# A change to a kernel

A Trainium2 kernel in raw Bass. Each change is traced through the code before it is run; then its result is given, and at the end why.

## The inputs

From the reference program:

~~~python
D_MODEL = 1024
BATCH = 1
SEQ = 1024
DEPTH = 2
DEC_BATCH = 8
DEC_SEQ = 8
PAST_LEN = 1024
PAGE_SIZE = 128
HEAD_DIM = 64
BLK = 128
DILATED = ((128, 1), (512, 4), (2048, 16))
N_DIL = len(DILATED)
H_A = D_MODEL // (2 * HEAD_DIM)
D_A = H_A * HEAD_DIM
QKV_A = N_DIL * 3 * D_A
D_B = D_MODEL // 2
GROUP_CH = 16
G_B = D_B // GROUP_CH
N_STATE = 64
H_C = D_MODEL // HEAD_DIM
KV_C = H_C // 4
WIN_C = 128
D_FF = 4 * D_MODEL
D_PLE = 256
N_AB = (DEPTH + 1) // 2
N_C = DEPTH // 2
RMS_EPS = 1e-6
NEG_INF = -1e30
kernel_name = 'hybrid_dilated_s5_sinkswa_decoder_step'
~~~

## The kernel

This version passes the check below. Parts that the changes do not touch are left out, as marked.

~~~python
from contextlib import ExitStack, contextmanager
import concourse.bass as bass
from concourse import mybir
from concourse.alu_op_type import AluOpType as ALU
F32 = mybir.dt.float32
F32R = mybir.dt.float32r
ACT = mybir.ActivationFunctionType
AX = mybir.AxisListType.X
P = 128
D_MODEL = 1024
KC = D_MODEL // P
HEAD_DIM = 64
N_STATE = 64
H_A = 8
H_C = 16
NB, NS = 8, 8
SAMPLE = NB * NS
SEQ = 1024
# ... lines 19 to 29 left out
ROW = 528
GAINS = ("pre_mix", "post_mix", "pre_ffn", "post_ffn", "ple")
SK = 128 + 3 * SAMPLE + 512 + 512
# ... lines 33 to 52 left out
class Count:
    def __init__(self, sem):
        self.sem, self.base, self.extra = sem, 0, 0
    @property
    def at(self):
        return self.base + self.extra
    def add(self, n=1):
        self.extra += n
        return self.at
@contextmanager
def turns(eng, n, per):
# ... lines 64 to 68 left out
    for c, k in per.items():
        assert c.extra == k, (c.sem, c.extra, k)
        c.base, c.extra = start[c] + n * k, 0
def build(nc, a):
    x_keep = nc.dram_tensor("x_keep", (P, KC, T), F32).ap()
    og = nc.dram_tensor("og", (3, SEQ, ROW), F32).ap()
# ... lines 75 to 84 left out
    mix = nc.dram_tensor("mix", (SEQ, 512), F32).ap()
    ys_turn = nc.dram_tensor("ys_turn", (NB, NS * 512), F32).ap()
    with ExitStack() as ctx:
        def region(name, cols, *stages):
            made = []
            for stage in stages:
                with ExitStack() as s:
                    for n, c, dt in stage:
                        made.append(s.enter_context(nc.sbuf_tensor(n, [P, c], dt)))
                    assert sum(c for _, c, _ in stage) <= cols, (name, stage)
            whole = ctx.enter_context(nc.sbuf_tensor(name, [P, cols], F32))
            return whole, *made
        def sb(name, cols, dt=F32):
            return ctx.enter_context(nc.sbuf_tensor(name, [P, cols], dt))
        def sem(name):
            return ctx.enter_context(nc.semaphore(name))
        w_raw = sb("w_raw", SLOT)
        w_hi = [sb(f"w_hi{i}", SLOT, F32R) for i in range(2)]
        w_lo = [sb(f"w_lo{i}", SLOT, F32R) for i in range(2)]
        ident, mean, mask, param = sb("ident", P), sb("mean", P), sb("mask", 3 * P), sb("param", N_PARAM)
# ... lines 105 to 118 stand in the diff
             ("sx", 4 * ST * NB, F32)],
            [("ktc_sb", 2048, F32), ("cm_sb", NB * SKC, F32), ("vc_in", 2048, F32)])
        (_, hid_hi0, hid_hi1, hid_lo0, hid_lo1, gate_hi, xd, v_sb, sc, ep, bc, bb, _, xt012, mix_in, ca, ub,
         kc_sb, vc_sb, qc_st, on_c) = region(
# ... lines 123 to 126 left out
            [("v_sb", 9 * 512, F32), ("sc", N_VEC * ST, F32), ("ep", 5 * 9 * ST, F32),
             ("bc", 4 * ST * 16 + 32, F32), ("bb", 2 * ST * 16, F32)],
            [("e2", 9 * 512 + 1296, F32), ("xt012", 3 * 1024, F32)],
            [("mix_in", 4096, F32)],
# ... lines 131 to 151 stand in the diff
        kt_sb = (kt_sb0, kt_sb1)
        psum = ctx.enter_context(nc.psum_tensor("psum", [P, 8, 512], F32))
        raw_in, hi_made, split, slot_done = sem("raw_in"), sem("hi_made"), sem("split"), sem("slot_done")
        full, free = sem("full"), (sem("free0"), sem("free1"))
        const_in = sem("const_in")
        x_half, x_in, x_out, x_made = sem("x_half"), sem("x_in"), sem("x_out"), sem("x_made")
        sq_made, sq_used, sums_read, inv_made = sem("sq_made"), sem("sq_used"), sem("sums_read"), sem("inv_made")
        tail_mm, tail_sq, tail_out, sig_made, kc_used, rst_mm = (
            sem(n) for n in ("tail_mm", "tail_sq", "tail_out", "sig_made", "kc_used", "rst_mm"))
        part_made, part_added, whole_sum = sem("part_made"), sem("part_added"), sem("whole_sum")
        scaled, hi_act, lo_made = sem("scaled"), sem("hi_act"), sem("lo_made")
        dve_own, act_own = sem("dve_own"), sem("act_own")
        q_ready, s_mm, s_masked, max_made, exp_made = (sem(n) for n in ("q_ready", "s_mm", "s_masked", "max_made", "exp_made"))
        pt_mm, pt_taken, pv_mm, o_made, o_out = (sem(n) for n in ("pt_mm", "pt_taken", "pv_mm", "o_made", "o_out"))
        turned, zeroed = sem("turned"), sem("zeroed")
        ss_max, vec_arg = sem("ss_max"), sem("vec_arg")
        out_done, kept, v_out, v_turned = sem("out_done"), sem("kept"), sem("v_out"), sem("v_turned")
        sx_in, vs_in, kv_used, mask_in = sem("sx_in"), sem("vs_in"), sem("kv_used"), sem("mask_in")
        ktc_in, cm_in, vc_here = sem("ktc_in"), sem("cm_in"), sem("vc_here")
        d_spread, us_spread = sem("d_spread"), sem("us_spread")
        k_in, v_in = (sem("k_in0"), sem("k_in1")), (sem("v_in0"), sem("v_in1"))
        qb_made, ss_mm, ss_masked, ss_exp, ss_norm = (sem(n) for n in ("qb_made", "ss_mm", "ss_masked", "ss_exp", "ss_norm"))
        st_mm, st_taken, spv_mm, spv_taken = (sem(n) for n in ("st_mm", "st_taken", "spv_mm", "spv_taken"))
        ssm_in, vec_act, u_out, ca_made, bt_made, bt_mm, b_evict, k_mm, k_evict, k_made, t_made, ca_parked, b_parked, k_parked, t_parked = (
            sem(n) for n in ("ssm_in", "vec_act", "u_out", "ca_made", "bt_made", "bt_mm", "b_evict", "k_mm", "k_evict",
                             "k_made", "t_made", "ca_parked", "b_parked", "k_parked", "t_parked"))
        kz_in, ub_in, bm_in, ubs_in, t_in, h0_in, d_in, ca_in, ys_out, ys_in = (
            sem(n) for n in ("kz_in", "ub_in", "bm_in", "ubs_in", "t_in", "h0_in", "d_in", "ca_in", "ys_out", "ys_in"))
        ut_mm, ut_act, ut_dve, v_mm, v_taken, ys_mm, ys_taken, hp_made, y_mm, y_taken, turn_mm, state_out = (
            sem(n) for n in ("ut_mm", "ut_act", "ut_dve", "v_mm", "v_taken", "ys_mm", "ys_taken", "hp_made", "y_mm",
# ... lines 182 to 189 stand in the diff
        HH, HL = tiles(h_hi, KC), tiles(h_lo, KC)
        GH, XDL, PLE = tiles(gate_hi, KC), tiles(xd_late, KC), tiles(ple, KC)
        SQ, SQ2 = tiles(tmp, 6), tiles(sq2, 2)
        rs2, sq7 = sq2[:, 0:T], sq2[:, T:2 * T]
        HIDH, HIDL = [tiles(t, 2) for t in hid_hi], [tiles(t, 2) for t in hid_lo]
        ZB, ZH, ZL = tiles(zb_, 4), tiles(z_hi, 4), tiles(z_lo, 4)
        CAE, CA = (t[:, :].rearrange("p (c j k n) -> p c j k n", c=2, j=ST, k=9) for t in (ca_e, ca))
        BT = bt[:, :].rearrange("p (c j k) -> p c j k", c=2, j=ST)
        KP = bt[:, :].rearrange("p (j h k) -> p j h k", j=ST, h=2)
        BB = bb[:, :].rearrange("p (c j n) -> p c j n", c=2, j=ST)
        TE, TT = (t[:, :].rearrange("p (c j b) -> p c j b", c=2, j=ST) for t in (t_e, t_tab))
        BM = b_mat[:, :].rearrange("p (c j k) -> p c j k", c=2, j=ST)
        DM = tiles(d_mat, 32)
        UB, UBS, YT = (t[:, :].rearrange("p (s f) -> p s f", s=L_BLK) for t in (ub, ubs, ub))
        UT, H0 = tiles(ut, 32), h0[:, :].rearrange("p (c j n) -> p c j n", c=2, j=ST)
        HV = hv[:, :].rearrange("p (c j n) -> p c j n", c=2, j=ST)
        V_CHUNKS = [(8 * z + j, n) for z in range(2) for j, n in ((0, 3), (3, 3), (6, 2))]
        V, VC, KCT = tiles(v_sb, 9), tiles(vc_sb, 9), tiles(kc_sb, 2)
        G = param[:, 0:80].rearrange("p (l k c) -> p l k c", l=2, k=5)
        QST, QCST = tiles(q_st, 8), tiles(qc_st, 16)
# ... lines 210 to 212 left out
        def prompt_cols(g, i):
            if g == 0:
                return lambda x: x[:, :, bass.ds(SAMPLE + i * P, P)]
            if g == 1:
                return lambda x: x[:, :, bass.ds(SAMPLE + i[1] * 512 + i[0], P, 4)]
            return lambda x: x[:, :, bass.ds(SAMPLE + i, P, 8)]
        def key_cols(g, i, nk):
            if nk == 1:
                return prompt_cols(g, i)
            if g == 0:
                return lambda x: x[:, :, bass.ds(SAMPLE - P + i * P, 2 * P)]
# ... lines 224 to 244 left out
        class Units:
            def __init__(self):
                self.full, self.done, self.free = Count(full), Count(slot_done), (Count(free[0]), Count(free[1]))
            def wait(self, eng, last):
                c = self.done if last else self.full
                eng.wait_ge(c.sem, c.add())
# ... lines 251 to 259 left out
            def per(self, *slots):
# ... lines 261 to 268 left out
        def _(sp):
            spl, stored, units = Count(split), Count(out_done), Units()
            made, oout, keeps = Count(o_made), Count(o_out), Count(kept)
# ... lines 272 to 287 left out
            def store(dst, src):
                sp.dma_start(dst, src).then_inc(out_done, 16)
# ... lines 290 to 302 left out
            def load_keys(n, b):
                sp.dma_start(kt_sb[b][:, :], a["kt_seen"][bass.ds(n, 1), :, :].rearrange("n p c -> p (n c)")).then_inc(k_in[b], 16)
# ... lines 305 to 309 left out
            def load_mask(z):
                c = slice(P, P + 3 * SAMPLE) if z else slice(0, SK)
                sp.dma_start(sm_sb[:, c], a["smask"][z, :, c]).then_inc(mask_in, 16)
# ... lines 313 to 316 left out
            for g in range(3):
# ... lines 318 to 337 left out
                if g == 0:
                    sp.wait_ge(ca_made, 1)
                    sp.dma_start(s5_ca, ca_e[:, :]).then_inc(ca_parked, 16)
                    sp.wait_ge(b_evict, 8)
                    sp.dma_start(s5_b, bm_e[:, :]).then_inc(b_parked, 16)
                    sp.wait_ge(k_made, 1)
                    sp.dma_start(s5_k[:, :, 7 * 16:15 * 16], bt[0:16, :].rearrange("p (g k) -> p g k", g=32)).then_inc(k_parked, 16)
                    feed_to(first + 7)
                    sp.wait_ge(t_made, 1)
                    sp.dma_start(s5_t, t_e[:, :]).then_inc(t_parked, 16)
                elif g == 1:
# ... lines 349 to 369 left out
                def tile(i, nk, before, after, g=g):
                    sp.wait_ge(o_made, made.add())
                    row = og[g]
                    if g == 0:
                        sp.dma_start(row[bass.ds(i * P, P), :], o_st[:, 0:ROW]).then_inc(o_out, 16)
                        oout.add(16)
                    elif g == 1:
# ... lines 377 to 391 stand in the diff
                            load_mask(0)
                        elif t >= 4 and t < 6:
                            load_values(0, 0, (t - 4,))
                sp.wait_ge(out_done, stored.at)
            sp.wait_ge(kept, keeps.at)
            sp.wait_ge(pv_mm, N_A_STEPS)
            sp.dma_start(tiles(qs, 3).rearrange("p g (j t) -> p g j t", j=4), qk_keep[:, :, 0:4, :]).then_inc(sx_in, 16)
            sp.dma_start(tiles(ks_new, 3).rearrange("p g (j t) -> p g j t", j=4),
                         qk_keep[:, :, 4:8, :]).then_inc(sx_in, 16)
            sp.dma_start(vs_new[0:SAMPLE, :], v_keep.rearrange("t g c -> t (g c)")).then_inc(vs_in, 16)
            used, smm, masked = Count(kv_used), Count(ss_mm), Count(ss_masked)
# ... lines 403 to 406 left out
                    load_keys(z * 2 + b, b)
                sp.wait_ge(ss_masked, masked.add())
                load_mask(z)
            def next_values(z):
# ... lines 411 to 427 stand in the diff
                    next_keys(z + 2)
                if z < 3:
                    next_values(z + 1)
# ... lines 431 to 438 stand in the diff
            sp.wait_ge(us_spread, 16 * L_BLK)
            sp.dma_start(ubs[0:NB, :], us_turn).then_inc(ubs_in, 16)
# ... lines 441 to 448 stand in the diff
            sp.wait_ge(ys_taken, 8)
            sp.dma_start(ys_turn, ubs[0:NB, :]).then_inc(ys_out, 16)
            sp.wait_ge(ys_out, 16)
            sp.dma_start(ys[0:SAMPLE, :], ys_turn.rearrange("n (s c) -> (n s) c", s=NS)).then_inc(ys_in, 16)
            sp.wait_ge(state_out, 1)
            store(a["st_s"], st_o[:, 2 * ST:])
            store(a["st_p"], st_o[:, 0:2 * ST])
            sp.wait_ge(y_mm, 4)
            sp.dma_start(mix_in[:, :].rearrange("p (t c) -> p t c", t=8), mix.rearrange("(t p) c -> p t c", p=P)).then_inc(mix_back, 16)
            sp.wait_ge(out_done, stored.at)
            for layer in range(2):
# ... lines 460 to 472 left out
                def copy_batch(n, layer=layer):
                    s = bass.ds(n, 1)
# ... lines 475 to 504 left out
                if layer == 0:
# ... lines 506 to 522 left out
                    sp.wait_ge(o_made, made.add(8))
# ... lines 524 to 532 left out
            sp.wait_ge(o_out, oout.at)
            sp.wait_ge(kept, keeps.at)
        @block.gpsimd
        def _(pool):
            def split_slot(slot, high, low):
# ... lines 538 to 540 left out
                pool.tensor_tensor(low[:, :], w_raw[:, :], high[:, :].bitcast(F32), ALU.subtract).then_inc(split, 1)
# ... lines 542 to 558 left out
        def _(pe):
# ... lines 560 to 698 left out
            def attend(g, heads, keys, vals):
# ... lines 700 to 765 left out
                per = {n_q: steps, n_mask: steps, n_exp: steps, n_ptt: steps, n_pv: steps, n_o: 1}
# ... lines 767 to 1034 left out
        def _(act):
            u, squ, lo, scl, tails, rd = Units(), Count(sq_used), Count(lo_made), Count(scaled), Count(tail_mm), Count(sums_read)
            xm, own = Count(x_made), Count(act_own)
            n_s, n_max, n_ptx, n_pt, n_pv, n_o, n_sc = (Count(s) for s in (s_mm, max_made, pt_mm, pt_mm, pv_mm, o_made, w_dif))
            n_turn, n_out = Count(turned), Count(o_out)
# ... lines 1040 to 1042 left out
            def log_of(dst, src):
                act.activation(dst, src, ACT.Ln, bias=param[:, C_EPS:C_EPS + 1]).then_inc(sums_read, 1)
                rd.add()
            def inverse_root(dst):
                act.wait_ge(sums_read, rd.at)
                act.activation(dst, dst, ACT.Exp, scale=-0.5).then_inc(inv_made, 1)
# ... lines 1049 to 1059 left out
            parts, wholes, squr = Count(part_added), Count(whole_sum), Count(sq_used)
            def high(dst, src, ready, n):
                act.wait_ge(ready, n)
                act.activation(dst, src, ACT.Copy).then_inc(hi_act, 1)
# ... lines 1064 to 1067 left out
            def take(dst, m, last, func=ACT.Copy, **kw):
                u.wait(act, last)
                act.activation(chunked(dst), UNIT[m % 2], func, **kw).then_inc(free[m % 2], 1)
# ... lines 1071 to 1082 left out
            def attend(g, heads):
                steps = heads // 2
                staged = QST if heads == H_A else QCST
                def stage(i, k):
                    late(s_mm, n_s.add() - steps)
                    for par in range(2):
                        rows = 64 * (par if heads == H_A else (k // 2) % 2)
                        q = prompt_cols(g, i)(XA[:, k:k + 1, :])[64 * par:64 * par + 64]
                        mm = act.activation(staged[rows:rows + 64, 2 * k + par:2 * k + par + 1, :], q, ACT.Copy,
                                            scale=HEAD_DIM ** -0.5)
                    mm.then_inc(q_ready, 1)
                def tile(i, nk, before, after):
                    if not before:
                        for k in range(steps):
                            stage(i, k)
                    def exps(k):
                        act.wait_ge(max_made, n_max.add())
                        late(pt_mm, n_ptx.add() - 2)
                        for hh in range(2):
                            h = 2 * k + hh
                            o = (k % 2) * 512 + hh * 256
                            mm = act.activation(pr[:, o:o + nk * P], sm[:, o:o + nk * P], ACT.Exp, bias=stat[:, h:h + 1],
                                                accum_out=stat[:, 16 + h:17 + h])
                        mm.then_inc(exp_made, 1)
                    def turned_out(k, nk):
                        act.wait_ge(pt_mm, n_pt.add())
                        late(pv_mm, n_pv.add() - 2)
                        o = (k % 2) * 512
# ... lines 1111 to 1116 stand in the diff
                    for k in range(steps):
                        if k >= 2:
                            turned_out(k - 2, nk)
                        elif before:
                            turned_out(steps - 2 + k, before[1])
# ... lines 1122 to 1127 stand in the diff
                        act.wait_ge(w_dif, n_sc.add())
                        act.activation(stat[:, 48:64], stat[:, 32:48], ACT.Exp).then_inc(w_exp, 1)
                    if after:
                        stage(after[0], steps - 1)
                    else:
                        turned_out(steps - 2, nk)
# ... lines 1134 to 1142 stand in the diff
            act.wait_ge(ssm_in, 32)
            act.activation(vec(V_DT), vec(V_DT), ACT.Exp).then_inc(vec_act, 1)
            for kc in range(KC):
                act.wait_ge(*((x_half, 16) if kc < 4 else (x_in, 16)))
# ... lines 1147 to 1149 left out
            log_of(chunked(rs[:, :]), UNIT[0])
            inverse_root(rs[:, :])
            norm_highs()
            act.wait_ge(vec_arg, 1)
            act.activation(vec(V_R), vec(V_X), ACT.Exp)
# ... lines 1155 to 1157 left out
            for k in range(1, 9):
                mm = act.activation(RP[:, :, k], vec(V_X), ACT.Exp, scale=float(k))
# ... lines 1160 to 1163 left out
            for g in range(3):
# ... lines 1165 to 1171 left out
                if g == 0:
                    for r in range(8):
                        act.wait_ge(bt_mm, r + 1)
                        act.activation(bm_e[:, 512 * r:512 * r + 512], psum[:, 6 + r % 2, :], ACT.Copy).then_inc(b_evict, 1)
# ... lines 1176 to 1181 left out
                attend(g, H_A)
            smx, stm, kvu = Count(ss_max), Count(st_mm), Count(kv_used)
            PT = tiles(sp_t, 12)
            def pair_exp():
                act.wait_ge(ss_max, smx.add())
                act.activation(s_sb[:, :], s_sb[:, :], ACT.Exp, bias=sstat[:, 0:1], accum_out=sstat[:, 1:2]).then_inc(ss_exp, 1)
# ... lines 1188 to 1194 left out
            for z in range(4):
                pair_probs_turned()
                if z < 3:
                    pair_exp()
# ... lines 1199 to 1211 stand in the diff
            act.wait_ge(ut_mm, 9)
            act.activation(UT[:, :, N_BLK:], psum[:, 4, 0:32 * NB].rearrange("p (g b) -> p g b", g=32), ACT.Copy).then_inc(ut_act, 1)
            act.wait_ge(zeroed, 2)
            for i, (j0, n) in enumerate(V_CHUNKS):
# ... lines 1216 to 1226 left out
            for z in range(2):
# ... lines 1228 to 1232 left out
                if z == 0:
# ... lines 1234 to 1237 left out
                    own.add()
                for r in (2 * z, 2 * z + 1):
# ... lines 1240 to 1242 left out
                    own.add()
                    high(ZH[:, r, :], ZB[:, r, :], act_own, own.at)
# ... lines 1245 to 1263 left out
            for layer in range(2):
                if layer == 1:
                    act.wait_ge(rst_mm, 1)
                    act.activation(rst[:, :], psum[:, 6, 0:72].rearrange("p (t k) -> p t k", k=8)[:, :, 0], ACT.Copy).then_inc(act_own, 1)
                    act.wait_ge(act_own, own.add())
# ... lines 1269 to 1307 left out
                def tail_taken(c):
                    kc, cols = cut(c * KC)
                    if c == 0:
                        act.wait_ge(part_added, parts.at)
# ... lines 1312 to 1413 left out
        def _(dve):
            u, lo, hi, own = Units(), Count(lo_made), Count(hi_act), Count(dve_own)
# ... lines 1416 to 1418 left out
            n_s, n_exp, n_pv, n_out, n_we, n_turn = (Count(s) for s in (s_mm, exp_made, pv_mm, o_out, w_exp, turned))
            def step(ins):
                ins.then_inc(dve_own, 1)
                dve.wait_ge(dve_own, own.add())
# ... lines 1423 to 1427 left out
            def low(dst, src, high_):
                dve.wait_ge(hi_act, hi.add())
                dve.tensor_tensor(dst, src, high_.bitcast(F32), ALU.subtract).then_inc(lo_made, 1)
# ... lines 1431 to 1434 left out
            def add_part(half, squares=TMP):
                dve.wait_ge(part_made, pm.add())
                dve.tensor_tensor(rs[:, :], rs[:, :], squares[:, half, :], ALU.add).then_inc(part_added, 1)
                dve.wait_ge(part_added, pa.add())
            def add_squares():
                dve.wait_ge(part_made, pm.add())
                dve.tensor_tensor(rs[:, :], rs[:, :], sq7, ALU.add).then_inc(part_added, 1)
# ... lines 1442 to 1456 left out
            def low_scaled(dst, layer, kind, kc, cols, high_):
                dve.wait_ge(hi_act, hi.add())
                dve.scalar_tensor_tensor(dst[:, kc, cols], XA[:, kc, cols], G[:, layer, kind, kc:kc + 1], high_[:, kc, cols].bitcast(F32),
                                         ALU.mult, ALU.subtract).then_inc(lo_made, 1)
                lo.add()
            def residual(layer, kind, X, high_, low_, tail):
# ... lines 1463 to 1466 left out
                def scale(i):
# ... lines 1468 to 1476 left out
                    dve.scalar_tensor_tensor(XA[:, kc, cols], XA[:, kc, cols], G[:, layer, kind, kc:kc + 1], rs[:, cols],
                                             ALU.mult, ALU.mult).then_inc(dve_own, 1)
                    own.add()
                def add_old(i, scaled_since):
                    c, kc, cols = cut(i)
                    dve.wait_ge(dve_own, own.at - scaled_since)
# ... lines 1483 to 1499 left out
            xmd = Count(x_made)
            def attend(g, heads):
                steps = heads // 2
                def sums_done(last):
                    sums = stat[:, 16:16 + heads]
                    if heads == H_C:
                        dve.wait_ge(w_exp, n_we.add())
                        step(dve.tensor_tensor(sums, sums, stat[:, 48:64], ALU.add))
# ... lines 1508 to 1521 stand in the diff
                        dst = on_c[:, :]
# ... lines 1523 to 1528 stand in the diff
                def tile(i, nk, before, after):
                    for k in range(steps):
                        dve.wait_ge(s_mm, n_s.add())
                        done = n_exp.at
                        late(exp_made, n_exp.add() - 2)
                        out = sm[:, (k % 2) * 512:(k % 2) * 512 + 512].rearrange("p (h c) -> p h c", h=2)[:, :, 0:nk * P]
                        m = mask[:, 2 * P:3 * P] if g == 2 else mask[:, 2 * P - nk * P:2 * P]
                        dve.tensor_tensor(out, psum[:, k % 2, :].rearrange("p (h c) -> p h c", h=2)[:, :, 0:nk * P],
                                          m.unsqueeze(1).broadcast_to([P, 2, nk * P]), ALU.add).then_inc(s_masked, 1)
                        if k == 0 and before:
                            sums_done(done)
                        dve.wait_ge(s_masked, n_mk.add())
                        red = dve.tensor_reduce(stat[:, 2 * k:2 * k + 2], out, AX, ALU.max, negate=True)
                        if heads == H_C:
                            step(red)
                            red = dve.tensor_tensor(stat[:, 2 * k:2 * k + 2], stat[:, 2 * k:2 * k + 2],
                                                    nsink[:, 2 * k:2 * k + 2], ALU.min)
# ... lines 1546 to 1551 stand in the diff
                        dve.wait_ge(max_made, n_s.at)
                        dve.tensor_tensor(stat[:, 32:48], param[:, C_SINK:C_SINK + 16], stat[:, 0:16], ALU.add).then_inc(w_dif, 1)
# ... lines 1554 to 1570 stand in the diff
                step(dve.tensor_tensor(vec(out), vec(x), vec(y), op))
            def vs(out, x, s1, op0, s2=None, op1=None):
                step(dve.tensor_scalar(vec(out), vec(x), s1, s2, op0, op1) if op1 else
                     dve.tensor_scalar(vec(out), vec(x), s1, None, op0))
            def tt(out, x, y, op):
                step(dve.tensor_tensor(out, x, y, op))
# ... lines 1577 to 1584 left out
            step(dve.scalar_tensor_tensor(vec(V_K), vec(V_T1), -6.28125, vec(V_TH), ALU.mult, ALU.add))
            step(dve.scalar_tensor_tensor(vec(V_K), vec(V_T1), -1.9353071795864769e-3, vec(V_K), ALU.mult, ALU.add))
            vs(V_COS, V_K, 1.5707963267948966, ALU.add)
            vs(V_T1, V_COS, PI, ALU.is_gt)
            step(dve.scalar_tensor_tensor(vec(V_COS), vec(V_T1), -6.283185307179586, vec(V_COS), ALU.mult, ALU.add))
            vs(V_COS, V_COS, -PI, ALU.max, PI, ALU.min)
            dve.tensor_scalar(vec(V_K), vec(V_K), -PI, PI, ALU.max, ALU.min).then_inc(vec_arg, 1)
            step(dve.memset(rs[:, :], 0.0))
# ... lines 1593 to 1674 left out
            dve.scalar_tensor_tensor(ca_e[:, 2304:4608], flat[0], -1.0, flat[1], ALU.mult, ALU.subtract).then_inc(ca_made, 1)
# ... lines 1676 to 1686 left out
            for r in range(4):
                dve.wait_ge(k_mm, r + 1)
                for h in range(2):
                    ins = dve.tensor_copy(KP[0:16, 4 * r:4 * r + 4, h, :], psum[0:16, 6 + h, :].rearrange("p (k n) -> p k n", k=4))
                    ins.then_inc(k_evict, 1)
# ... lines 1692 to 1700 left out
            for k in range(7):
                n = 1 << k
                ins = powers(n, k + 3, TE[:, 0, :, 0:n], TE[:, 1, :, 0:n], TE[:, 0, :, n:2 * n], TE[:, 1, :, n:2 * n], X3)
                if k < 6:
                    step(ins)
                else:
                    ins.then_inc(t_made, 1)
# ... lines 1708 to 1714 left out
            QSF, QB = qs[:, :].rearrange("p (g j t) -> p g j t", g=3, j=4), qb[:, :].rearrange("p (g b j c) -> p g b j c", g=3, b=2, j=4)
# ... lines 1716 to 1718 left out
            OAS = tiles(oas, 4)
            def pair_queries(z):
                late(ss_mm, 2 * z)
                for b in range(2):
                    for par in range(2):
                        rows = slice(64 * par, 64 * par + 64)
                        out = QB[rows][:, :, b, :, 16 * b + 8 * par:16 * b + 8 * par + 8]
                        ins = dve.tensor_scalar(out, QSF[rows, :, :, bass.ds(z * 16 + b * 8, 8)], HEAD_DIM ** -0.5, None, ALU.mult)
                    ins.then_inc(qb_made, 1)
            def pair_softmax():
# ... lines 1729 to 1732 left out
                dve.tensor_tensor(s_sb[:, 0:320], psum[:, 0, 0:320], sm_sb[:, 0:320], ALU.add)
                dve.tensor_tensor(s_sb[:, 320:SK].rearrange("p (b c) -> p b c", b=2), psum[:, 1:3, :],
                                  sm_sb[:, 320:SK].rearrange("p (b c) -> p b c", b=2), ALU.add).then_inc(ss_masked, 1)
                dve.wait_ge(ss_masked, smk.add())
                dve.tensor_reduce(sstat[:, 0:1], s_sb[:, :], AX, ALU.max, negate=True).then_inc(ss_max, 1)
                dve.wait_ge(ss_exp, sse.add())
                step(dve.reciprocal(sstat[:, 2:3], sstat[:, 1:2]))
                dve.tensor_scalar(s_sb[:, :], s_sb[:, :], sstat[:, 2:3], None, ALU.mult).then_inc(ss_norm, 1)
            def pair_taken(z):
                dve.wait_ge(spv_mm, spv.add())
                for par in range(2):
                    rows = slice(64 * par, 64 * par + 64)
                    for b in range(2):
                        at = 16 * b + 8 * par
                        src = psum[rows, 6, 256 + b * P:256 + b * P + P].rearrange("p (j c) -> p j c", j=4)[:, :, at:at + 8]
                        ins = copy(OAS[rows, :, z * 16 + b * 8:z * 16 + b * 8 + 8], src)
                        if not (par and b):
                            step(ins)
                ins.then_inc(spv_taken, 1)
# ... lines 1752 to 1790 stand in the diff
                dve.tensor_copy(UT[:, 4 * r:4 * r + 4, 0:N_BLK], psum[:, r % 4, :].rearrange("p (g b) -> p g b", g=4)).then_inc(ut_dve, 1)
            dve.memset(HV[:, :, :, 0:1], 0.0).then_inc(zeroed, 1)
            R1, R2, R3, R4 = (rx[:, 1024 * k:1024 * k + 1024].rearrange("p (j b) -> p j b", j=8) for k in range(4))
            dve.wait_ge(t_in, 16)
            for z in range(2):
# ... lines 1796 to 1800 left out
                tt(R2, vi, ti, ALU.mult)
                tt(R3, R1, R2, ALU.add)
                dve.tensor_tensor(R1, vi, tr, ALU.mult)
                tt(R2, vr, ti, ALU.mult)
                tt(R4, R1, R2, ALU.subtract)
                for j in range(8):
                    r = s5k[:, 8 * z + j:8 * z + j + 1].broadcast_to([P, N_BLK])
                    dve.tensor_tensor_scan(R1[:, j, :], r, R3[:, j, :], 0.0, ALU.mult, ALU.add)
                    ins = dve.tensor_tensor_scan(R2[:, j, :], r, R4[:, j, :], 0.0, ALU.mult, ALU.add)
                step(ins)
                dve.tensor_tensor(R3, R1, tr, ALU.mult)
                tt(R4, R2, ti, ALU.mult)
                tt(vr, R3, R4, ALU.subtract)
                dve.tensor_tensor(R3, R1, ti, ALU.mult)
                tt(R4, R2, tr, ALU.mult)
# ... lines 1816 to 1818 left out
            SX = [sx[:, 128 * k:128 * k + 128].rearrange("p (j n) -> p j n", j=ST) for k in range(4)]
            ar, ai = (s5k[:, ST * k:ST * k + ST].unsqueeze(2).broadcast_to([P, ST, NB]) for k in (1, 2))
            STS = st_o[:, 2 * ST:].rearrange("p (c j n) -> p c j n", c=2, j=ST)
# ... lines 1822 to 1829 left out
            dve.tensor_copy(st_o[:, 0:2 * ST].rearrange("p (c j) -> p c j", c=2), HV[:, :, :, N_BLK]).then_inc(state_out, 1)
# ... lines 1831 to 1837 left out
            def mixed_pair(k):
                for t in (2 * k, 2 * k + 1):
                    cols = slice(SAMPLE + t * P, SAMPLE + t * P + P)
                    dve.wait_ge(mix_high, t + 1)
                    dve.tensor_tensor(HL[:, 0:4, cols], psum[:, 6 + t % 2, :].rearrange("p (k c) -> p k c", c=P),
                                      HH[:, 0:4, cols].bitcast(F32), ALU.subtract).then_inc(mix_low, 1)
# ... lines 1844 to 1852 left out
            for layer in range(2):
                if layer == 1:
# ... lines 1855 to 1857 left out
                    for m in range(8):
                        u.wait(dve, m % 2 == 1)
                        dve.tensor_tensor(chunked(XA[:, m, :]), UNIT[m % 2], chunked(rs[:, :]), ALU.mult).then_inc(free[m % 2], 1)
# ... lines 1861 to 1863 left out
                    for m in range(2):
                        u.wait(dve, m == 1)
                        dve.tensor_tensor(chunked(KCT[:, m, :]), UNIT[m], chunked(rs[:, :]), ALU.mult).then_inc(free[m], 1)
# ... lines 1867 to 1875 left out
                    for j in range(2):
                        for o in range(2):
                            for par in range(2):
# ... lines 1879 to 1881 left out
                                ins = dve.tensor_scalar(out.rearrange("p n y q -> p y n q"), src.rearrange("p y (n q) -> p y n q", n=NB),
# ... lines 1883 to 1885 left out
                    ins.then_inc(qb_made, 1)
                    dve.wait_ge(cm_in, 16)
                    for half in range(2):
# ... lines 1889 to 1898 left out
                        dve.tensor_tensor(S4, S4, at(24).unsqueeze(2).broadcast_to([P, 4, SKC]), ALU.mult).then_inc(ss_norm, 1)
# ... lines 1900 to 1902 left out
                    for j in range(2):
                        for o in range(2):
                            for par in range(2):
                                src = O[64 * o:64 * o + 64, :, j * 64 + o * 32 + par * 8:j * 64 + o * 32 + 32]
                                for y in range(2):
                                    ins = dve.tensor_copy(
# ... lines 1909 to 1912 left out
                    ins.then_inc(spv_taken, 1)
# ... lines 1914 to 1981 left out
def _layouts(i):
# ... lines 1983 to 2056 left out
    h0 = [states(f(k)[0].transpose(1, 2, 0)) for k in ("state_b_re", "state_b_im")]
# ... lines 2058 to 2125 left out
~~~

## The check

Each version is built for the chip and then run in the instruction-level simulator with its race detector on. The run must end, and the outputs must be finite and agree with the reference within bounds. A version can fail by a data race, a semaphore race, a deadlock, NaN or inf, wrong values, a read of memory that it has not written, or a refusal by the build. The simulator fills memory that was never written with NaN and refuses most reads of bytes that still belong to an earlier tile.

## Change 1, to the kernel above

~~~diff
--- before.py
+++ after.py
@@ -105,14 +105,14 @@
         oas = sb("oas", 4 * SAMPLE)
         nsink = sb("nsink", 17)
         s5k = sb("s5k", 3 * ST)
-        (_, tmp, rs, sq2, rst, side_lo, _, side_hi, q_st, sm, pr, pt, o_st, stat, vs_new, ks_new, sstat, og_in, c_w, ca_e, t_e, xt3, t_tab, h0, st_o, sx,
+        (_, tmp, rs, sq2, rst, side_lo, _, side_hi, q_st, sm, pr, pt, o_st, stat, og_a, c_w, vs_new, ks_new, sstat, ca_e, t_e, xt3, t_tab, h0, st_o, sx,
          ktc_sb, cm_sb, vc_in) = region(
             "region_e", 5680,
             [("tmp", 2 * T, F32), ("rs", T, F32), ("sq2", 2 * T, F32), ("rst", 9, F32)],
             [("side_lo", 2 * T, F32R), ("e0", T, F32), ("side_hi", 2 * T, F32R)],
             [("q_st", 1024, F32), ("sm", 1024, F32), ("pr", 1024, F32), ("pt", 1024, F32),
-             ("o_st", ROW, F32), ("stat", 128, F32)],
-            [("vs_new", 3 * 512, F32), ("ks_new", 12 * SAMPLE, F32), ("sstat", 16, F32), ("og_in", 2 * 3 * ROW, F32), ("c_w", 128, F32)],
+             ("o_st", ROW, F32), ("stat", 128, F32), ("og_a", 512, F32), ("c_w", 128, F32)],
+            [("vs_new", 3 * 512, F32), ("ks_new", 12 * SAMPLE, F32), ("sstat", 16, F32)],
             [("ca_e", 2 * ST * 9 * 16, F32)],
             [("t_e", 2 * ST * N_BLK, F32), ("xt3", 1024, F32)],
             [("t_tab", 2 * ST * N_BLK, F32), ("h0", 2 * ST * NB, F32), ("st_o", 2 * ST + 2 * ST * NB, F32),
@@ -131,21 +131,21 @@
             [("ca", 2 * ST * 9 * 16, F32), ("ub", L_BLK * 512, F32)],
             [("kc_sb", 2 * T, F32), ("vc_sb", 9 * 256, F32), ("qc_st", 2048, F32), ("on_c", 1024, F32)])
         hid_hi, hid_lo = (hid_hi0, hid_hi1), (hid_lo0, hid_lo1)
-        (xa, z_lo, z_hi, sp_t, qb, qs, so, c_acc, bt, _, x12, _, bm_e, d_mat, _, b_mat,
+        (xa, z_lo, z_hi, sp_t, qb, qs, so, bt, _, x12, _, bm_e, d_mat, _, b_mat,
          cs_s, cs_t, ocs, cstat) = region(
             "xa", KC * T,
             [("z_lo", 4 * T, F32R), ("z_hi", 4 * T, F32R)],
-            [("sp_t", 12 * P, F32), ("qb", 768, F32), ("qs", 12 * SAMPLE, F32), ("so", 256, F32), ("c_acc", 1024, F32)],
+            [("sp_t", 12 * P, F32), ("qb", 768, F32), ("qs", 12 * SAMPLE, F32), ("so", 256, F32)],
             [("bt", 4096, F32), ("e3", 32, F32), ("x12", 2 * 2304, F32)],
             [("e4", 4128, F32), ("bm_e", 4096, F32)],
             [("d_mat", 4096, F32), ("e6", 512, F32), ("b_mat", 4096, F32)],
             [("cs_s", NB * SKC, F32), ("cs_t", 2048, F32), ("ocs", 512, F32), ("cstat", 64, F32)])
-        (_, h_hi, h_lo, xd_late, ple, kt_sb0, kt_sb1, va, s_sb, sm_sb, hv, ut, rx, ys, ubs, _, zb_) = region(
+        (_, h_hi, h_lo, xd_late, ple, kt_sb0, kt_sb1, va, s_sb, sm_sb, og_b, hv, ut, rx, ys, ubs, _, zb_) = region(
             "region_bc", 2 * KC * T,
             [("h_hi", KC * T, F32R), ("h_lo", KC * T, F32R)],
             [("xd_late", KC * T, F32), ("ple", KC * T, F32)],
             [("kt_sb0", 4 * sum(SEEN), F32), ("kt_sb1", 4 * sum(SEEN), F32), ("va", 9 * 512, F32), ("s_sb", SK, F32),
-             ("sm_sb", SK, F32)],
+             ("sm_sb", SK, F32), ("og_b", 512, F32)],
             [("hv", 2 * ST * S5_COLS, F32), ("ut", 32 * (N_BLK + NB), F32), ("rx", 4 * 1024, F32), ("ys", 512, F32),
              ("ubs", L_BLK * 512, F32)],
             [("e5", 12 * T, F32), ("zb", 4 * T, F32)])
@@ -182,8 +182,7 @@
                              "y_taken", "turn_mm", "state_out"))
         w_dif, w_exp, comb_made, so_made, mix_back, mix_high, mix_low = (
             sem(n) for n in ("w_dif", "w_exp", "comb_made", "so_made", "mix_back", "mix_high", "mix_low"))
-        mix_out = (sem("mix_out0"), sem("mix_out1"))
-        og_loaded = (sem("og_loaded0"), sem("og_loaded1"))
+        mix_out, og_loaded = sem("mix_out"), sem("og_loaded")
         def tiles(t, n):
             return t[:, :].rearrange("p (n c) -> p n c", n=n)
         XA, XD, TMP = tiles(xa, KC), tiles(xd, KC), tiles(tmp, 2)
@@ -377,15 +376,22 @@
                         dst = row.rearrange("(h n r) c -> h r n c", h=2, r=4)[i[1], bass.ds(i[0], 1), :, :]
                         sp.dma_start(dst.rearrange("r n c -> (r n) c"), o_st[:, 0:ROW]).then_inc(o_out, 16)
                         oout.add(16)
-                    else:
-                        dst = row.rearrange("(n r) c -> r n c", r=8)[bass.ds(i, 1), :, :]
-                        sp.dma_start(dst.rearrange("r n c -> (r n) c"), o_st[:, 0:ROW]).then_inc(o_out, 16)
-                        oout.add(16)
                 if g < 2:
                     over_tiles(sp, g, {made: 1, oout: 16}, tile)
                 else:
+                    older = og[0:2].rearrange("g (n r) c -> r n g c", r=8)
+                    def load_older(t):
+                        sp.dma_start(og_a[:, :], older[t, :, 0, 0:512]).then_inc(og_loaded, 16)
+                        sp.dma_start(og_b[:, :], older[t, :, 1, 0:512]).then_inc(og_loaded, 16)
+                        sp.dma_start(c_w[:, 64:96].rearrange("p (g c) -> p g c", g=2), older[t, :, :, 512:528]).then_inc(og_loaded, 16)
+                    sp.wait_ge(o_out, oout.at)
+                    load_older(0)
                     for t in range(8):
-                        tile(t, 1, None, None)
+                        sp.wait_ge(comb_made, t + 1)
+                        sp.dma_start(mix.rearrange("(n r) c -> r n c", r=8)[t], og_a[:, :]).then_inc(mix_out, 16)
+                        sp.wait_ge(mix_out, 16 * (t + 1))
+                        if t < 7:
+                            load_older(t + 1)
                         if t in (0, 2):
                             load_keys(t // 2, t // 2)
                         elif t == 3:
@@ -411,17 +417,6 @@
                 for b in range(2):
                     sp.wait_ge(kv_used, used.add())
                     load_values(z * 2 + b, b)
-            def load_outputs(t):
-                sp.dma_start(tiles(og_in, 2)[:, t % 2, :].rearrange("p (g c) -> p g c", g=3),
-                             og[:, P * t:P * t + P, :].rearrange("g p c -> p g c")).then_inc(og_loaded[t % 2], 16)
-            def mixed(t):
-                sp.wait_ge(comb_made, t + 1)
-                sp.dma_start(mix[P * t:P * t + P, :], c_acc[:, t % 2 * 512:t % 2 * 512 + 512]).then_inc(mix_out[t % 2], 16)
-                if t < 6:
-                    load_outputs(t + 2)
-            sp.wait_ge(o_out, oout.at)
-            load_outputs(0)
-            load_outputs(1)
             next_keys(1)
             for z in range(4):
                 if z < 2:
@@ -431,8 +426,6 @@
                 else:
                     sp.wait_ge(b_parked, 16)
                     sp.dma_start(b_mat[:, :], s5_b).then_inc(bm_in, 16)
-                mixed(2 * z)
-                mixed(2 * z + 1)
             sp.wait_ge(ca_parked, 16)
             sp.wait_ge(kv_used, 8)
             sp.wait_ge(ss_norm, 4)
@@ -441,8 +434,6 @@
             sp.dma_start(t_tab[:, :], s5_t).then_inc(t_in, 16)
             sp.dma_start(h0[:, :], a["h0"]).then_inc(h0_in, 16)
             sp.wait_ge(spv_taken, 4)
-            sp.wait_ge(mix_out[0], 64)
-            sp.wait_ge(mix_out[1], 64)
             sp.wait_ge(d_spread, 16 * L_BLK)
             sp.dma_start(d_mat[:, :], s5_d.rearrange("p g k -> p (g k)")).then_inc(d_in, 16)
             sp.dma_start(ca[:, :], s5_ca).then_inc(ca_in, 16)
@@ -1111,6 +1102,9 @@
                         act.activation(pt[:, o:o + 512].rearrange("p (h c) -> p h c", h=2)[:, :, 0:nk * P],
                                        psum[:, 2 + k % 2, :].rearrange("p (h c) -> p h c", h=2)[:, :, 0:nk * P],
                                        ACT.Copy).then_inc(pt_taken, 1)
+                    def weights_exp():
+                        act.wait_ge(w_dif, n_sc.add())
+                        act.activation(c_w[:, 32:56], c_w[:, 8:32], ACT.Exp).then_inc(w_exp, 1)
                     def outputs_high(i):
                         high(HH[:, :, bass.ds(i * P + SAMPLE, P)],
                              psum[:, 6:8, :].rearrange("p b (k c) -> p (b k) c", c=P), turned, n_turn.add())
@@ -1122,6 +1116,8 @@
                         exps(k)
                         if k == 4 and before and heads == H_C:
                             outputs_high(before[0])
+                        if k == 3 and before and g == 2:
+                            weights_exp()
                         if k and after:
                             stage(after[0], k - 1)
                     if heads == H_C:
@@ -1134,9 +1130,13 @@
                         turned_out(steps - 1, nk)
                         if heads == H_C:
                             outputs_high(i)
+                        elif g == 2:
+                            weights_exp()
                 per = {n_s: steps, n_max: steps, n_ptx: steps, n_pt: steps, n_pv: steps}
                 if heads == H_C:
                     per |= {n_sc: 1, n_turn: 1}
+                elif g == 2:
+                    per[n_sc] = 1
                 over_tiles(act, g, per, tile)
             def vec(v):
                 return sc[:, v * ST:(v + 1) * ST]
@@ -1199,13 +1199,7 @@
                 def outputs_out():
                     act.wait_ge(kv_used, kvu.add(2))
                     act.activation(so[:, :], psum[:, 6, 0:256], ACT.Copy).then_inc(so_made, 1)
-                if z < 3:
-                    outputs_out()
-                for b in range(2):
-                    act.wait_ge(w_dif, n_sc.add())
-                    act.activation(c_w[:, b * 64 + 32:b * 64 + 56], c_w[:, b * 64 + 8:b * 64 + 32], ACT.Exp).then_inc(w_exp, 1)
-                if z == 3:
-                    outputs_out()
+                outputs_out()
             for r in range(0, 8, 2):
                 act.wait_ge(ut_mm, r + 1)
                 act.activation(UT[:, 4 * r:4 * r + 4, 0:N_BLK], psum[:, r % 4, :].rearrange("p (g b) -> p g b", g=4), ACT.Copy).then_inc(ut_act, 1)
@@ -1508,14 +1502,17 @@
                     else:
                         dve.wait_ge(exp_made, last)
                         late(o_out, n_out.at)
-                        dve.tensor_copy(o_st[:, 512:520], sums)
-                        dve.tensor_copy(o_st[:, 520:528], stat[:, 0:8])
+                        dst = c_w[:, 96:112] if g == 2 else o_st[:, 512:528]
+                        dve.tensor_copy(dst[:, 0:8], sums)
+                        dve.tensor_copy(dst[:, 8:16], stat[:, 0:8])
                     step(dve.reciprocal(stat[:, 64:64 + heads], sums))
                 def outputs():
                     dve.wait_ge(pv_mm, n_pv.add(steps))
                     inv = stat[:, 64:64 + heads].unsqueeze(2).broadcast_to([P, heads, HEAD_DIM])
                     if heads == H_A:
-                        dst, n = o_st[:, 0:512], n_out.add(16)
+                        dst = o_st[:, 0:512]
+                        if g < 2:
+                            n_out.add(16)
                     else:
                         late(turned, n_turn.at)
                         n_turn.add()
@@ -1523,6 +1520,28 @@
                     dve.tensor_tensor(dst.rearrange("p (h d) -> p h d", h=heads),
                                       psum[:, 4:4 + heads // 8, :].rearrange("p b (h d) -> p (b h) d", h=8), inv, ALU.mult)\
                         .then_inc(o_made, 1)
+                IN = c_w[:, 64:112].rearrange("p (g c) -> p g c", g=3)
+                W = c_w[:, 0:64]
+                E = W[:, 32:56].rearrange("p (g h) -> p g h", g=3)
+                D = W[:, 8:32].rearrange("p (g h) -> p g h", g=3)
+                parts = [x[:, 0:512].rearrange("p (h d) -> p h d", h=8) for x in (og_a, og_b, o_st)]
+                def weights():
+                    dve.wait_ge(og_loaded, n_old.add(48))
+                    tt(W[:, 0:8], IN[:, 0, 8:16], IN[:, 1, 8:16], ALU.min)
+                    tt(W[:, 0:8], W[:, 0:8], IN[:, 2, 8:16], ALU.min)
+                    dve.tensor_tensor(D, W[:, 0:8].unsqueeze(1).broadcast_to([P, 3, 8]), IN[:, :, 8:16], ALU.subtract).then_inc(w_dif, 1)
+                def combine():
+                    dve.wait_ge(w_exp, n_we.add())
+                    tt(E, E, IN[:, :, 0:8], ALU.mult)
+                    tt(W[:, 0:8], E[:, 0], E[:, 1], ALU.add)
+                    tt(W[:, 0:8], W[:, 0:8], E[:, 2], ALU.add)
+                    step(dve.reciprocal(W[:, 56:64], W[:, 0:8]))
+                    tt(D, E, W[:, 56:64].unsqueeze(1).broadcast_to([P, 3, 8]), ALU.mult)
+                    for n in range(3):
+                        ins = dve.tensor_tensor(parts[n], parts[n], D[:, n].unsqueeze(2).broadcast_to([P, 8, HEAD_DIM]), ALU.mult)
+                    step(ins)
+                    tt(parts[1], parts[0], parts[1], ALU.add)
+                    dve.tensor_tensor(parts[0], parts[1], parts[2], ALU.add).then_inc(comb_made, 1)
                 def outputs_low(i):
                     low(HL[:, :, bass.ds(i * P + SAMPLE, P)], psum[:, 6:8, :].rearrange("p b (k c) -> p (b k) c", c=P),
                         HH[:, :, bass.ds(i * P + SAMPLE, P)])
@@ -1546,6 +1565,10 @@
                         red.then_inc(max_made, 1)
                         if k == 2 and before:
                             outputs()
+                            if g == 2:
+                                weights()
+                        if k == 3 and before and g == 2:
+                            combine()
                         if k == 5 and before:
                             outputs_low(before[0])
                     if heads == H_C:
@@ -1554,17 +1577,22 @@
                     if not after:
                         sums_done(n_exp.at)
                         outputs()
+                        if g == 2:
+                            weights()
+                            combine()
                         if heads == H_C:
                             outputs_low(i)
                 per = {n_s: steps, n_exp: steps, n_mk: steps, n_pv: steps}
-                if heads == H_A:
+                if heads == H_A and g < 2:
                     per[n_out] = 16
+                elif heads == H_A:
+                    per |= {n_old: 48, n_we: 1}
                 else:
                     per |= {own: steps + 2, n_we: 1, n_turn: 1, hi: 1, lo: 1}
                 if heads == H_A:
-                    per[own] = 1
+                    per[own] = 10 if g == 2 else 1
                 over_tiles(dve, g, per, tile)
-            n_mk = Count(s_masked)
+            n_mk, n_old = Count(s_masked), Count(og_loaded)
             def vec(v, n=1):
                 return sc[:, v * ST:(v + n) * ST]
             def vv(out, x, y, op):
@@ -1752,39 +1780,11 @@
             pair_queries(0)
             pair_softmax()
             pair_queries(1)
-            def combine(t):
-                b = t % 2
-                IN = og_in[:, b * 3 * ROW:(b + 1) * 3 * ROW].rearrange("p (g c) -> p g c", g=3)
-                W = c_w[:, b * 64:b * 64 + 64]
-                acc = c_acc[:, b * 512:b * 512 + 512].rearrange("p (h d) -> p h d", h=8)
-                og_o = [IN[:, g, 0:512].rearrange("p (h d) -> p h d", h=8) for g in range(3)]
-                dve.wait_ge(og_loaded[b], 16 * (t // 2 + 1))
-                nm, ls = IN[:, :, 520:528], IN[:, :, 512:520]
-                tt(W[:, 0:8], nm[:, 0], nm[:, 1], ALU.min)
-                tt(W[:, 0:8], W[:, 0:8], nm[:, 2], ALU.min)
-                E = W[:, 32:56].rearrange("p (g h) -> p g h", g=3)
-                D = W[:, 8:32].rearrange("p (g h) -> p g h", g=3)
-                dve.tensor_tensor(D, W[:, 0:8].unsqueeze(1).broadcast_to([P, 3, 8]), nm, ALU.subtract).then_inc(w_dif, 1)
-                dve.wait_ge(w_exp, n_we.add())
-                tt(E, E, ls, ALU.mult)
-                tt(W[:, 0:8], E[:, 0], E[:, 1], ALU.add)
-                tt(W[:, 0:8], W[:, 0:8], E[:, 2], ALU.add)
-                step(dve.reciprocal(W[:, 56:64], W[:, 0:8]))
-                tt(D, E, W[:, 56:64].unsqueeze(1).broadcast_to([P, 3, 8]), ALU.mult)
-                for g in range(3):
-                    ins = dve.tensor_tensor(og_o[g], og_o[g], D[:, g].unsqueeze(2).broadcast_to([P, 8, HEAD_DIM]), ALU.mult)
-                step(ins)
-                step(dve.tensor_tensor(og_o[1], og_o[0], og_o[1], ALU.add))
-                if t >= 2:
-                    dve.wait_ge(mix_out[b], 16 * (t // 2))
-                dve.tensor_tensor(acc, og_o[1], og_o[2], ALU.add).then_inc(comb_made, 1)
             for z in range(4):
                 if z < 3:
                     pair_softmax()
                 if z < 2:
                     pair_queries(z + 2)
-                combine(2 * z)
-                combine(2 * z + 1)
                 pair_taken(z)
             for r in range(1, 8, 2):
                 dve.wait_ge(ut_mm, r + 1)
~~~

### Trace

1. The hunks, in order.
- region_e: `og_in` goes. `og_a` (512) and `c_w` (128) join the stage of `q_st, sm, pr, pt, o_st, stat`.
- `xa`: `c_acc` goes. region_bc: `og_b` (512) is added after `sm_sb`.
- `mix_out` and `og_loaded` become single semaphores.
- SP, g == 2: the calls of `tile(t, 1, None, None)` go, and with them the o_st stores, their `o_out` increments and the `made.add()` waits. New are `load_older`, the wait on `comb_made`, the store of `og_a` to `mix` and the wait on `mix_out`.
- SP sample phase: `load_outputs`, `mixed` and two `mix_out` waits go.
- ACT: `weights_exp` moves into attend for g == 2; the exps in the z loop go.
- DVE: sums go to `c_w[:, 96:112]` for g == 2; `weights` and `combine` move into attend; `per` changes; `combine(t)` goes.

2. Space. region_e stage: 4·1024 + 528 + 128 + 512 + 128 = 5392 of 5680 columns, so it fits. `og_a` is 4752..5264 and `c_w` is 5264..5392. For region_bc, SEEN is not printed, but SK without the sample part is 1152 and `va` is 9·512. With sum(SEEN) = 1152 the stage is 3·4608 + 2·1344 + 512 = 17024 of 17472, which fits.

3. Does `per[own] = 10` match? `sums_done` has one step. `weights` has two `tt`. `combine` has E, W, W, reciprocal and D (5), one step after the three multiplies, and one `tt` of parts: 7. The sum is 10. `n_old` gets 48 from three DMAs of 16, and `n_we` and `n_sc` get 1. The counts agree.

4. Can SP, DVE and ACT lock? Load 0 waits only for `o_out` of groups 0 and 1: 16 tiles, 256. `sums_done` in g == 2 waits for at most that same `n_out.at`. Tile 1 at k = 2 on DVE: `outputs()`, then `weights()` waits og_loaded ≥ 48 and raises w_dif. At k = 3 DVE raises `max_made` before `combine()`. ACT at k = 3 runs `exps(3)` and then `weights_exp()`, so it has its max and w_dif. DVE gets w_exp and raises comb_made to 1. SP then stores, waits mix_out ≥ 16, and loads tile 1's older parts. The last tile does both in its tail. There is no cycle.

5. Does a load overwrite live data? `og_a`, `og_b` and `c_w[:, 64:96]` are reloaded only after comb_made ≥ t + 1, raised by the last DVE reader, and after mix_out ≥ 16(t + 1), which is the full completion of the store. The three loads share one semaphore, but DVE waits for their full sum, and loads of t + 1 are not issued before comb_made t + 1. `c_w[:, 96:112]` is written at k = 0 of the next tile, after combine's stepped reads. The E columns are read by DVE before the next w_dif releases ACT. These places are ordered.

6. Numbers of the combination. `IN[:, 0:2]` comes from columns 512:528 of og, sums first and negated maxima next. `IN[:, 2]` gets sums, then `stat[:, 0:8]`. The reads `IN[:, :, 8:16]` and `IN[:, :, 0:8]` match. Rows use the stride-8 order of group 2 on both load and store. All operands are SBUF, so DVE and DMA may use them. The data of og groups 0 and 1 has landed by o_out ≥ 256; that full-count wait is what the Trainium skill's DMA page asks of a dependent DMA.

7. `og_b` lies at about 16512 of region_bc, inside `h_lo` (8736..17472), chunk 7. May `load_older(0)` land while PE still reads h_lo for group 2's projection? The wait on o_out only proves group 1 finished. SP's lines 349 to 369, which may store group 2's q, k and v first, are left out. This stays open.

8. What else did the removed SP calls do? Each `tile` ran `sp.wait_ge(o_made, made.add())`. Before the change, `made` stood at 8 after g = 0, 16 after g = 1 and 24 after g = 2. Now `over_tiles(sp, g, {made: 1, oout: 16}, tile)` runs for g < 2 only, and nothing printed adds for g = 2: `made` stays at 16.

9. Does DVE also stop raising o_made in g = 2? No: `outputs()` still ends in `.then_inc(o_made, 1)` for every heads value. The semaphore reaches 24 after group 2 and 32 after the eight H_C tiles of layer 1.

10. Is `made` used later? Yes, in SP's layer 0 part: `sp.wait_ge(o_made, made.add(8))`. Before the change this was o_made ≥ 32, the end of the sink attention. Now it is o_made ≥ 24, met since the end of the dilated attention, before layer 0's feed-forward begins. The wait orders nothing there any more.

11. What does it guard? Lines 524 to 532 are left out, but the printed waits on `cm_in` and the stage `ktc_sb` (2048), `cm_sb`, `vc_in` (2048) in region_e indicate layer 1's cached keys, mask and values, loaded for the sample attention. `ktc_sb` is at columns 0..2048, the same bytes as `q_st` and `sm`, and under `tmp` (0..2184). `vc_in` falls on `rs`, `pr`, `pt` or `o_st`. Nothing printed between slot feeding and attention's end holds SP. The DMA writes can thus meet DVE writes of `sm` in the sink attention.

12. Does `oout` suffer likewise? Its additions and the `o_out` increments were both removed, so the final `sp.wait_ge(o_out, oout.at)` balances. DVE's `n_out` also stops adding. ACT's `n_out` has no printed use.

13. Removed waits of the sample phase: d_mat no longer shares bytes with c_acc, and mix is complete because SP waited for each mix_out up to 128 before `mix_in` is loaded. Nothing is lost there.

14. Weighing. The new combine is balanced. The certain loss is the count: SP's `made` is eight short, so the only printed wait between the sink attention's tiles and the later SP loads passes at 24 rather than 32. A DMA into aliased region_e bytes is then unordered with the attention's accesses, and the race detector should report it before wrong values are compared. The open og_b question points to the same class. The forecast is a data race; wrong values would be the second guess.

Verdict before the run: it fails with a data race (chance of passing: 9 in 100).

### Result

The version failed with a data race.

~~~text
RaceCondition: Single-core race (core 0)
WRITE(vc_in) without proper synchronization with prior op READ(stat) which is DVE instruction #1437, but this WRITE is only synchronized with DVE instructions through #1436. The current op is SDMA packets on HWDGE queue of SP (qSPDynamicHW) engines 0,1,2,3,4,5,6,7,8,9,10,11,12,13,14,15 (#273 on engine 0).
Prior Instruction I-18695 : DVE TensorTensor wait:S[w_exp]>=16 out=[dt.float32@stat_set+16:[[128, 128], [1, 16]]] in=[dt.float32@stat_set+16:[[128, 128], [1, 16]], dt.float32@stat_set+48:[[128, 128], [1, 16]]] op=AluOpType.add  update:S[dve_own]++1
Current Instruction I-651 :  SP DMACopy wait:S[o_made]>=24 out=[dt.float32@vc_in_set:[[2048, 128], [256, 8], [1, 256]]] in=[dt.float32@in_vc_set:[[256, 128], [32768, 8], [1, 256]]] queue=qSPDynamicHW mode=Copy oob_is_err=True cce_op=AluOpType.bypass single_packet=False ant_dge_precooked=True  update:S[vc_here]+=16
~~~

## Trying a fix

Step 10 found it: `made.add(8)` starts from 16, so the `vc_in` DMA on SP waits for `S[o_made]>=24` instead of 32. DVE's sink-attention read of `stat`, with its own wait `S[w_exp]>=16`, is unordered. Group 2's eight must be counted again.

~~~diff
--- before.py
+++ after.py
@@ -387,4 +387,5 @@
                     sp.wait_ge(o_out, oout.at)
                     load_older(0)
+                    made.add(8)
                     for t in range(8):
                         sp.wait_ge(comb_made, t + 1)
~~~

With eight added, `made` is 24 after group 2, so the later wait becomes `o_made` >= 32, after the eighth `H_C` tile; it is reachable, since `outputs()` still raises `o_made` 32 times. The per-tile waits stay replaced by `comb_made`. `over_tiles` is finished with `made`, so no assertion sees the addition. The run had reached `w_exp` 16 cleanly, which weakens the `og_b` doubt; a fault hidden in layer 1 remains the risk. Chance of passing: 90 in 100.

The patched version passed the check.

The run confirms that the restored count closes the race and exposes no second fault in the simulator; the patched version was not run on a chip. The patch cures the fault. It adds a count but no instruction, restores the later wait to its old value, and gives up no part of the change. `made.add(16)` at the later wait in layer 0 would serve as well, but leaves the count wrong until then.

## Why change 1 failed

The rule that decides the case is that a wait for at least a count orders only what comes before the increments that it counts. A running count in Python from which a later wait is computed must therefore include every increment that comes before the work for which that wait is meant, even where the consumer no longer waits for each one. It comes from the `Count` class and the `then_inc` on DVE. Before the change, SP's eight group 2 calls of `tile` kept the two in step.

On a chip the DMA could overwrite `stat` or its neighbours in the last tile: engines meet only through semaphores, as the Trainium skill's overview says. Likely harm, not run.

The trace in hindsight. The forecast was right. Steps 8 to 10 decided it. Step 11 goes too far for the load in the message: that load is ordered after DVE #1436, and the last tile's DVE writes of `sm` come before #1437. Only the end of the last tile is shown to be exposed, not the sink attention as a whole.

Recounted: 5392 columns, 10 `own` steps, 256 for `o_out`, 128 for `mix_out`. Step 11 rested on left-out lines for what the wait guards, and listed "`rs`, `pr`, `pt` or `o_st`" without `stat`, the buffer the message names. It could not see the ordering that reached DVE #1436.

Step 7's doubt about `og_b` over `h_lo` is settled for the simulator: the patched version has the same load and passes. It settles nothing about a chip.

To carry over. When a change removes a consumer's loop of counted waits but the producer still increments that semaphore, recompute every later wait that uses the same running count, and check which aliased buffers that wait protected.
